# A change to a kernel

A Trainium2 kernel in Tile. Each change is traced through the code before it is run; then its result is given, and at the end why.

## The inputs

From the reference program:

~~~python
D_MODEL = 1024
BATCH = 1
SEQ = 1024
DEPTH = 1
DEC_BATCH = 8
DEC_SEQ = 16
PAST_LEN = 512
CHUNK = 64
EPS = 1e-6
SSD_HEADS = 16
SSD_HEAD_DIM = 64
D_SSM = SSD_HEADS * SSD_HEAD_DIM
SSD_GROUPS = 2
D_STATE = 128
CONV_W = 4
D_CONV = D_SSM + 2 * SSD_GROUPS * D_STATE
FOX_HEADS = 8
FOX_HEAD_DIM = 64
D_FOX = FOX_HEADS * FOX_HEAD_DIM
Q_BLOCK = 128
D_MIX = D_SSM + D_FOX
SPLIT_SIZES = (D_SSM, D_CONV, SSD_HEADS, D_FOX, D_FOX, D_FOX, FOX_HEADS)
D_IN_PROJ = sum(SPLIT_SIZES)
D_FF = 4 * D_MODEL
kernel_name = "hybrid_ssd_fox_streaming_step"
_first_inputs = setup_inputs
_narrow_inputs = setup_inputs
~~~

The reference program's inputs, by name, type and shape:

~~~text
x_prompt: float32 [1, 1024, 1024]
x_sample: float32 [8, 16, 1024]
cache_k: float32 [1, 8, 512, 8, 64]
cache_v: float32 [1, 8, 512, 8, 64]
cache_logf: float32 [1, 8, 512, 8]
state_ssm: float32 [1, 8, 16, 64, 128]
state_conv: float32 [1, 8, 3, 1536]
norm1_w: float32 [1, 1024]
w_in: float32 [1, 1024, 4120]
conv_w: float32 [1, 4, 1536]
conv_b: float32 [1, 1536]
dt_bias: float32 [1, 16]
A_log: float32 [1, 16]
D_skip: float32 [1, 16]
ssd_norm_w: float32 [1, 1024]
f_bias: float32 [1, 8]
q_norm_w: float32 [1, 64]
k_norm_w: float32 [1, 64]
w_out: float32 [1, 1536, 1024]
norm2_w: float32 [1, 1024]
w_up: float32 [1, 1024, 4096]
w_down: float32 [1, 4096, 1024]
~~~

## The kernel

This version passes the check below. Parts that the changes do not touch are left out, as marked.

~~~python
from contextlib import ExitStack, contextmanager
import concourse.bass as bass
import concourse.tile as tile
from concourse import mybir
F32 = mybir.dt.float32
BF16 = mybir.dt.bfloat16
F32R = mybir.dt.float32r
I32 = mybir.dt.int32
AF = mybir.ActivationFunctionType
ALU = mybir.AluOpType
AX = mybir.AxisListType
PSUM = bass.MemoryType.PSUM
DRAM = bass.MemoryType.DRAM
P = 128
D_MODEL = 1024
SEQ = 1024
NB = 8
TS = 16
PAST = 512
T = SEQ + NB * TS
NT = T // P
NTP = SEQ // P
TB = 384
NTB = T // TB
KD = D_MODEL // P
HS = 16
HF = 8
DF = 4096
EPS = 1e-6
NEG = -1e30
NS = 2
MS = 5
NX = 5
MA = 2
MB = 0
FS = 6.0
M1 = 7
GS = 1
GB = 2
MY = 2
SB = 4
XB = 1
UT = "dumc"
DT = "so"
class Parts:
    def __init__(self, hi, lo):
        self.hi, self.lo = hi, lo
    def __getitem__(self, i):
        part, k = i
        return self.hi[:, k] if part == 0 else self.lo[k // 2][:, k % 2]
class Trunk:
    def __init__(self, nc, tc, I, O):
        self.nc, self.tc, self.I, self.O = nc, tc, I, O
        self.n = 0
    def pool(self, name, bufs=1, side="left", space=None):
        kw = dict(name=name, bufs=bufs, reuse_waits="tile")
        if space is not None:
            kw["space"] = space
        else:
            kw["side"] = side
        g = self.tc.tile_pool(**kw)
        return g
    def t(self, pool, shape, dt, tag, bufs=None):
        self.n += 1
        kw = {} if bufs is None else {"bufs": bufs}
        return pool.tile(shape, dt, tag=tag, name=f"{tag}_{self.n}", **kw)
    def psum(self, tag):
        if tag == "t" and self.turn:
            tag = self.turn[0]
            self.turn = self.turn[::-1]
        return self.t(self.pp[tag], [P, 512], F32, tag)
    @contextmanager
    def later(self, by=1000000):
        self.tc.cur_priority += by
        try:
            yield
        finally:
            self.tc.cur_priority -= by
    def rsqrt(self, pool, v, out, n):
        nc = self.nc
        ti = self.t(pool, [P, n], I32, "rs_i")
        y = self.t(pool, [P, n], F32, "rs_y")
        a = self.t(pool, [P, n], F32, "rs_a")
        xh = self.t(pool, [P, n], F32, "rs_x")
        nc.vector.tensor_scalar(ti, v.bitcast(I32), 1, None, op0=ALU.logical_shift_right)
        nc.vector.tensor_scalar(y.bitcast(I32), ti, -1.0, float(0x5F3759DF), op0=ALU.mult, op1=ALU.add)
        nc.vector.tensor_scalar(xh, v, -0.5, None, op0=ALU.mult)
        for it in range(3):
            nc.vector.tensor_tensor(a, y, y, op=ALU.mult)
            nc.vector.tensor_tensor(a, a, xh, op=ALU.mult)
            nc.vector.scalar_tensor_tensor(out if it == 2 else y, a, 1.5, y, op0=ALU.add, op1=ALU.mult)
    def split(self, src, n, raw_pool, pool, tag, bufs, lo="v"):
        nc = self.nc
        raw = self.t(raw_pool, [P, n], F32, "wraw")
        nc.sync.dma_start(raw, src)
        w = self.t(pool, [P, 2, n], F32R, tag, bufs)
        nc.scalar.activation(w[:, 0, :], raw, AF.Copy)
        eng = nc.vector if lo == "v" else nc.gpsimd
        eng.tensor_tensor(w[:, 1, :], raw, w[:, 0, :].bitcast(F32), op=ALU.subtract)
        return w
    def mm(self, out, lhsT, rhs, start, stop):
        self.nc.tensor.matmul(out, lhsT, rhs, start=start, stop=stop)
    def consts(self):
        nc, I = self.nc, self.I
# ... lines 105 to 112 left out
        ones = c["ones"] = onesr.bitcast(F32)
        nc.scalar.activation(self.t(p, [P, 1], F32, "act"), ones[:, 0:1], AF.Copy)
        ident = c["ident"] = self.t(p, [P, P], F32, "ident")
        nc.gpsimd.affine_select(ident, ones, pattern=[[-1, P]], compare_op=ALU.is_equal,
                                fill=0.0, base=0, channel_multiplier=1)
# ... lines 118 to 126 left out
        nc.gpsimd.affine_select(tri, ones, pattern=[[1, P]], compare_op=ALU.is_ge,
                                fill=0.0, base=0, channel_multiplier=-1)
        sl = c["sl"] = self.t(p, [P, P], F32, "sl")
        nc.gpsimd.affine_select(sl, ones, pattern=[[-1, P]], compare_op=ALU.is_gt,
                                fill=0.0, base=0, channel_multiplier=1)
        bon = c["bon"] = self.t(self.cp, [P, P], F32, "bon")
        nc.gpsimd.affine_select(bon, ones, pattern=[[-TS, NB], [0, TS]], compare_op=ALU.is_ge,
                                fill=0.0, base=0, channel_multiplier=1)
# ... lines 135 to 139 left out
    def params(self):
        nc, I, cp = self.nc, self.I, self.cp
        nc.sync.dma_start(self.bias24, I["bias24"].partition_broadcast(P))
        self.dsk = self.t(cp, [P, 8], F32, "dsk")
        nc.sync.dma_start(self.dsk, I["dsk"])
        self.snw = self.t(cp, [P, 8], F32, "snw")
        nc.sync.dma_start(self.snw, I["snw"])
        nc.vector.tensor_scalar(self.snw, self.snw, 0.5, None, op0=ALU.mult)
        self.w2 = self.t(self.cp0, [P, KD], F32, "w2")
        nc.sync.dma_start(self.w2, I["n2w"])
    def hi_tile(self, tb, dt):
        return self.t(self.xa if tb == 0 else self.xp, [P, KD, TB], dt, f"xh{tb}", 1)
    def lo_tile(self, tb, i, dt):
        return self.t(self.xa if tb == 0 else self.xp, [P, 2, TB], dt, f"xl{tb}{i}", 1)
    def load_x(self, tb, pr):
        nc, I = self.nc, self.I
# ... lines 156 to 174 left out
        ps = self.psum("t")
# ... lines 176 to 180 left out
        self.rsqrt(pr, v, r, 3)
    def bcast_tok(self, pool, r, out, tag="t", dg=None):
        nc = self.nc
        rp = self.t(pool, [P, 2, 3], F32R, "rp", 1)
        nc.vector.tensor_copy(rp[:, 0], r)
        nc.vector.tensor_tensor(rp[:, 1], r, rp[:, 0].bitcast(F32), op=ALU.subtract)
        ps = self.psum(tag)
        for i in range(2):
            d = self.t(pool, [P, 3, P], F32R, "diag", 2) if dg is None else dg[i]
            nc.vector.tensor_tensor(d, self.c["ident"].unsqueeze(1).to_broadcast([P, 3, P]),
                                    rp[:, i].bitcast(F32).unsqueeze(2).to_broadcast([P, 3, P]), op=ALU.mult)
            self.mm(ps[:, :TB], self.c["onesr"], d.rearrange("p a b -> p (a b)"), i == 0, i == 1)
        nc.scalar.activation(out, ps[:, :TB], AF.Copy)
    def qkv(self):
        nc, I, O, c = self.nc, self.I, self.O, self.c
        dp = self.dp
# ... lines 197 to 295 left out
    def gates(self):
        nc, I, O, c = self.nc, self.I, self.O, self.c
        with self.pool("g1", 1) as p:
            N = NT * 24
# ... lines 300 to 323 left out
    def scans(self):
        nc, I, c = self.nc, self.I, self.c
        cp, dp = self.cp, self.dp
        with self.pool("sc1", 1) as p:
# ... lines 328 to 416 left out
            nc.sync.dma_start(self.nckTd, nT)
    def put_row(self, k, r, src):
        d = {"q1": self.QS, "k1": self.KS}.get(k)
        if d is None:
            d = self.rows[k][:, r, :, :]
        else:
            d = d[:, d.shape[1] - 4 + r, :].rearrange("h (i t) -> h i t", t=P)
        self.nc.sync.dma_start(d.rearrange("h i t -> i h t"), src)
    def product(self, ps, ws, xh):
        for k in range(KD):
            w = ws[k // 4]
            o = (k % 4) * P
            self.mm(ps[:, :TB], w[:, 0, o:o + P], xh[0, k], k == 0, False)
            self.mm(ps[:, :TB], w[:, 0, o:o + P], xh[1, k], False, False)
            self.mm(ps[:, :TB], w[:, 1, o:o + P], xh[0, k], False, k == KD - 1)
    def dense_in(self, order):
        nc, I, O, c = self.nc, self.I, self.O, self.c
        p = self.dtmp
        for cb in order:
# ... lines 436 to 472 left out
            yield 11.7
    def dense_z(self, tbs):
        nc, I = self.nc, self.I
        for cb in range(8):
# ... lines 477 to 492 left out
        for w, src in (("k", self.KS[2 * g + h]), ("q", self.QS[2 * g + h])):
# ... lines 494 to 508 left out
    def fox_max(self):
# ... lines 510 to 520 left out
        for g in range(4):
            for h in range(2):
                r = self.fox_operands(g, h, 1, p, 1)
                for bank in (((0, 0), (2, 0)), ((1, 0), (5, 1)), ((3, 0),), ((4, 0),), ((4, 1), (6, 1)),
# ... lines 525 to 528 left out
                    for i, a in bank:
                        W = (i + 1) * P
# ... lines 531 to 550 left out
        nc.vector.tensor_tensor(nm, m.unsqueeze(2).to_broadcast([P, 64, 2]), nm, op=ALU.subtract)
# ... lines 552 to 570 left out
    def fox_prompt(self):
# ... lines 572 to 574 left out
        for g in range(4):
# ... lines 576 to 599 left out
            for h in range(2):
                x, y = slice(64 * h, 64 * h + 64), slice(64 - 64 * h, 128 - 64 * h)
                r, v = ops[h], vs[h]
                for a in range(2):
                    o, li = ol[a][:, 0], ol[a][:, 1]
                    po = self.psum("mo"[a])
                    J = 4 * a + 4
# ... lines 607 to 639 left out
    def fox_sample(self):
        nc, I, c = self.nc, self.I, self.c
        p = self.fsp
        if True:
# ... lines 644 to 677 left out
            for b in range(NB):
# ... lines 679 to 684 left out
                D = self.t(p, [P, PAST + P], F32, "D")
# ... lines 686 to 730 left out
    def ssd_load(self, g, ch, sx, nb):
        nc, p = self.nc, self.sp
        acsT = self.acsTd.rearrange("(c h) t -> c h t", h=HS)
        M = self.t(p, [P, 8, P], F32, "M", 3)
        nc.sync.dma_start(M, acsT[ch, 8 * g:8 * g + 8, :].partition_broadcast(P))
        bt = self.t(p, [P, P], F32, "bt", 2)
        nc.sync.dma_start(bt, self.bcD[g][ch])
        ct = self.t(self.sps if sx else p, [P, P], F32, "ct" + sx, nb)
        nc.sync.dma_start(ct, self.bcD[2 + g][ch])
        x = self.t(p, [P, 4, P], F32, "x", 2)
        nc.sync.dma_start(x, self.xD[g][ch].rearrange("b p t -> p b t"))
        return M, bt, ct, x
    def ssd_diag(self, g, ch, sx, nb, st=None):
# ... lines 744 to 746 left out
        E = None
        if smp:
            E = self.t(self.sps, [P, 4, P], F32, "E" + sx, nb)
# ... lines 750 to 764 left out
        ps = self.psum("c")
# ... lines 766 to 771 left out
        nc.vector.tensor_tensor(M, M, cb.unsqueeze(1).to_broadcast([P, 8, P]), op=ALU.mult)
        ps = self.psum("t")
# ... lines 774 to 781 left out
        pd = self.psum("o")
# ... lines 783 to 796 left out
        nc, O, p = self.nc, self.O, self.sp
# ... lines 798 to 811 left out
    def ssd_sample(self):
        nc, I, O, c, p = self.nc, self.I, self.O, self.c, self.sps
        fl = lambda a: a.rearrange("p a b -> p (a b)")
        for g in range(2):
            y, ct, E, bk, xt = self.ssd_diag(g, NTP, "s", 1)
            D = self.t(self.dp, [NB, 4, TS, 640], F32, f"xbD{g}")
# ... lines 818 to 828 left out
            for q in range(2):
# ... lines 830 to 848 left out
                for i in range(4):
                    b = 4 * q + i
                    if b % 2 == 0:
                        S = self.t(p, [P, 640], F32R, "xb", XB)
# ... lines 853 to 866 left out
        tb, o = ch // 3, (ch % 3) * P
# ... lines 868 to 884 left out
        rv = self.t(p, [P, 6], F32, "rv", 1)
        v = self.t(p, [P, 6], F32, "v", 1)
        ps = self.psum(tag)
# ... lines 888 to 905 left out
    def out_ssd(self, tb):
        nc = self.nc
        mx = self.ms[tb]
        if tb == 1:
            x2 = Parts(self.hi_tile(0, F32), [self.lo_tile(0, i, F32) for i in range(4)])
            self.x2 = [None] + [[x2[part, k] for k in range(KD)] for part in range(2)]
        for m in range(KD):
            xx = self.t(self.dz, [P, TB], F32, "zr", 2) if tb == 0 else self.x2[tb][m]
            nc.sync.dma_start(xx, self.I["xT"][tb, :, m, :])
            ps = self.psum("d")
            for g in range(2):
# ... lines 917 to 924 left out
            if tb == 0:
                nc.scalar.dma_start(self.x2d[m], xx)
    def out_fox(self):
        nc = self.nc
        p = self.n2p
        n = 0
        mf = []
        for tb in range(NTB):
            tags = (("ka1", "kb1", "qa1"), ("qb1", "eh", "eh"), ("eh", "eh", "ol", "ol"))[tb]
            mf.append([])
            for k, tag in enumerate(tags):
                f = F32 if tag == "ol" else F32R
                m = self.t(self.fx2 if tag[1:] in ("a1", "b1") else self.fxp, [P, 2, 512], f, tag, {"eh": 4, "ol": 2}.get(tag, 1))
                m = m[:, :, 0:P if k == 3 else TB]
                src = self.mFd[k][tb][:, :, TB - P:TB] if k == 3 else self.mFd[k][tb]
                nc.sync.dma_start(m if tag == "ol" else m.bitcast(F32), src)
                mf[tb].append([(m.bitcast(F32R) if tag == "ol" else m, 0)])
        a, b = self.mo
        mf[0].append([(a[:, :, 0:TB], 0)])
        mf[1].append([(a[:, :, TB:512], 0), (b[:, :, 0:256], 128)])
        mf[2][3].insert(0, (b[:, :, 256:512], 0))
        mf[2][3][1] = (mf[2][3][1][0], 256)
        accs = [self.t(self.mtp, [P, TB], F32, f"rb{tb}", 1) for tb in range(2)]
        accs.append(self.t(self.mtp, [P, 2, TB], F32, "sq", 1)[:, 0])
        for m in range(KD):
            w = self.split(self.I["wof"][m], 512, self.wr, self.wp, "w", 4, "v")
            w2 = self.w2[:, m:m + 1]
            for tb in range(NTB):
                xx, xw, acc = self.x2[tb][m], self.xw[tb], accs[tb]
                if tb == 0:
                    nc.sync.dma_start(xx, self.x2d[m])
                ps = self.psum("dsducd"[n % 6])
                n += 1
                for k in range(4):
                    o = k * P
                    for i, (x, t) in enumerate(mf[tb][k]):
                        out = ps[:, t:t + x.shape[2]]
                        self.mm(out, w[:, 0, o:o + P], x[:, 0, :], k == 0, False)
                        self.mm(out, w[:, 0, o:o + P], x[:, 1, :], False, False)
                        self.mm(out, w[:, 1, o:o + P], x[:, 0, :], False, k == 3 and i == len(mf[tb][k]) - 1)
                nc.vector.tensor_tensor(xx, ps[:, :TB], xx, op=ALU.add)
                nc.scalar.activation(xw[:, 0, m, :], xx, AF.Copy, scale=w2)
                nc.vector.scalar_tensor_tensor(xw[:, 1, m, :], xx, w2, xw[:, 0, m, :].bitcast(F32),
                                               op0=ALU.mult, op1=ALU.subtract)
                if m == 0:
                    nc.scalar.activation(acc, xx, AF.Square)
                else:
                    sq = self.t(self.mtp, [P, 4, P], F32, "z", 2).rearrange("p a b -> p (a b)")[:, 0:TB]
                    nc.scalar.activation(sq, xx, AF.Square)
                    nc.gpsimd.tensor_tensor(acc, acc, sq, op=ALU.add)
        for tb in range(NTB):
            ps = self.psum("tos"[tb])
            for j in range(3):
                self.mm(ps[:, j:j + 1], accs[tb][:, j * P:(j + 1) * P], self.c["ones"][:, 0:1], True, True)
            v = self.t(p, [P, 3], F32, "n2v", 2)
            rv = self.t(p, [P, 3], F32, "n2r", 2)
            nc.vector.tensor_scalar(v, ps[:, 0:3], 1.0 / D_MODEL, EPS, op0=ALU.mult, op1=ALU.add)
            self.rsqrt(p, v, rv, 3)
            self.bcast_tok(p, rv, self.r2b[:, tb * TB:(tb + 1) * TB], "tos"[tb])
    def mlp(self):
        nc, I, O = self.nc, self.I, self.O
        NG = DF // 512
        wp, wr = self.wp, self.wr
        with self.pool("mh", 6) as hp, self.pool("mt", 2) as p:
            hid = {}
            def up(f):
                ws = [self.split(I["wu"][f, :, i * 512:(i + 1) * 512], 512, wr, wp, "w", 4) for i in range(2)]
                h = hid[f] = self.t(hp, [P, 2, T], F32R, "h")
                for tb in range(NTB):
                    ps = self.psum(UT[(3 * f + tb) % len(UT)])
                    xw = self.xw[tb]
                    for k in range(KD):
                        o = (k % 4) * P
                        w = ws[k // 4]
                        self.mm(ps[:, :TB], w[:, 0, o:o + P], xw[:, 0, k, :], k == 0, False)
                        self.mm(ps[:, :TB], w[:, 0, o:o + P], xw[:, 1, k, :], False, False)
                        self.mm(ps[:, :TB], w[:, 1, o:o + P], xw[:, 0, k, :], False, k == KD - 1)
                    ts = slice(tb * TB, (tb + 1) * TB)
                    r = self.t(p, [P, TB], F32, "r")
                    nc.vector.tensor_tensor(r, ps[:, :TB], self.r2b[:, ts], op=ALU.mult)
                    nc.vector.scalar_tensor_tensor(r, r, 0.0, r, op0=ALU.max, op1=ALU.mult)
                    nc.scalar.activation(h[:, 0, ts], r, AF.Copy)
                    nc.gpsimd.tensor_tensor(h[:, 1, ts], r, h[:, 0, ts].bitcast(F32), op=ALU.subtract)
            def down(g):
                for m in range(KD):
                    w = self.split(I["wd"][g, :, m * 512:(m + 1) * 512], 512, wr, wp, "w", 4)
                    for tb in range(NTB):
                        ts = slice(tb * TB, (tb + 1) * TB)
                        ps = self.psum(DT[(3 * m + tb) % len(DT)])
                        for k in range(4):
                            o = k * P
                            h = hid[4 * g + k]
                            self.mm(ps[:, :TB], w[:, 0, o:o + P], h[:, 0, ts], k == 0, False)
                            self.mm(ps[:, :TB], w[:, 0, o:o + P], h[:, 1, ts], False, False)
                            self.mm(ps[:, :TB], w[:, 1, o:o + P], h[:, 0, ts], False, k == 3)
                        xx = self.x2[tb][m]
                        nc.vector.tensor_tensor(xx, ps[:, :TB], xx, op=ALU.add)
                        if g == NG - 1:
                            nc.sync.dma_start(O["yT"][m * P:(m + 1) * P, ts], xx)
                for k in range(4):
                    del hid[4 * g + k]
            for f in range(4):
                up(f)
            for g in range(NG):
                if g + 1 < NG:
                    up(4 * g + 4)
                    up(4 * g + 5)
                down(g)
                if g + 1 < NG:
                    up(4 * g + 6)
                    up(4 * g + 7)
    def beside(self, a, b, n):
        for _ in a:
            for _ in range(n):
                next(b, None)
            yield
    def weave(self, dense, chain):
        for _ in chain:
            pass
        with self.later():
            for _ in dense:
                pass
    def build(self):
        nc, tc, I, O = self.nc, self.tc, self.I, self.O
        from itertools import chain
        with ExitStack() as es:
            self.cp0 = es.enter_context(self.pool("const0"))
            c1 = ExitStack()
            self.cp = cp = c1.enter_context(self.pool("const1", 1, "right"))
            self.dp = dp = es.enter_context(self.tc.tile_pool(name="dram", bufs=1, space=DRAM))
            pb = es.enter_context(self.pool("psb", 2, space=PSUM))
            s3, s12 = ExitStack(), ExitStack()
            pt = s3.enter_context(self.pool("pst", 1, space=PSUM))
            self.turn = "tc"
            pc = s12.enter_context(self.pool("psc", 2, space=PSUM))
            self.pp = {"d": pb, "t": pt, "c": pt, "s": pc, "o": pc}
            ld = lambda pl, nm, shape, src: (lambda t: (nc.sync.dma_start(t, src), t)[1])(self.t(pl, shape, F32, nm))
# ... lines 1062 to 1066 left out
            self.decs = self.t(cp, [P, NB, HS], F32, "decs")
            self.xD = [self.t(dp, [NT, 4, P, P], F32, f"xD{g}") for g in range(2)]
            self.zD = [[self.t(dp, [3, 4, P, P], F32, f"zD{g}{tb}") for tb in range(NTB)] for g in range(2)]
            self.bcD = [self.t(dp, [NT, P, P], F32, f"bcD{g}") for g in range(4)]
            self.x2d = [self.t(dp, [P, TB], F32, f"x2d{m}") for m in range(KD)]
            self.yD = [[self.t(dp, [P, 4, P], F32, f"yD{g}{ch}") for ch in range(NT)] for g in range(2)]
            self.ms, self.sq, self.mo = {}, {}, []
            self.mFd = [[self.t(dp, [P, 2, TB], F32, f"mFd{g}{tb}") for tb in range(NTB)] for g in range(4)]
            ws, xs = ExitStack(), ExitStack()
            self.wp = ws.enter_context(self.pool("w", 4, "right"))
            self.wr = ws.enter_context(self.pool("wr", 3, "right"))
            self.xa = ws.enter_context(self.pool("xa", 1, "right"))
            self.xp = xs.enter_context(self.pool("xh", 1, "right"))
            self.r1b = self.t(self.xp, [P, T], F32, "r1b")
            self.cF = self.t(cp, [P, NTP, HF], F32, "cF")
            self.nlc = self.t(cp, [P, NTP, HF], F32, "nlc")
            self.qkTd = self.t(dp, [P, 2, 4, P], F32, "qkTd")
# ... lines 1084 to 1149 left out
            def some_fox(step):
                while step > 0:
                    u = next(fp, None)
                    if u is None:
                        break
                    step -= u
# ... lines 1156 to 1163 left out
            with self.later():
                for tb in range(NTB):
                    self.out_ssd(tb)
            fr_.close()
            p4.close()
            xs.close()
            x2p = ws.enter_context(self.pool("x2", 1, "right"))
            x20 = self.t(x2p, [P, KD, TB], F32, "x20")
            self.x2[0] = [x20[:, k] for k in range(KD)]
            xwp = ws.enter_context(self.pool("xw", 1, "right"))
            self.xw = [self.t(xwp, [P, 2, KD, TB], F32R, f"xw{tb}") for tb in range(NTB)]
            self.r2b = self.t(xwp, [P, T], F32, "r2b")
            with self.pool("n2", 1) as self.n2p:
                with self.later():
                    self.out_fox()
            fx_.close()
            mt.close()
            with self.later():
                self.mlp()
            ws.close()
            c1.close()
            s3.close()
def layout(inp):
    import numpy as np
    g = {k: np.asarray(v) for k, v in inp.items()}
    a = {}
    x = np.concatenate([g["x_prompt"].reshape(SEQ, D_MODEL), g["x_sample"].reshape(NB * TS, D_MODEL)], 0)
    a["xT"] = x.T.reshape(KD, P, NTB, TB).transpose(2, 1, 0, 3)
    w = g["w_in"][0]
    oz, oc, od, oq, ok, ov, of = 0, 1024, 2560, 2576, 3088, 3600, 4112
    gs = []
    for i in range(4):
        cols = [w[:, o + i * P:o + (i + 1) * P] for o in (oq, ok, ov)]
        if i == 0:
            cols = [w[:, od:od + 16], w[:, of:of + 8]] + cols
        m = np.concatenate(cols, 1)
        gs.append(m.reshape(KD, P, -1).transpose(1, 0, 2).reshape(P, -1))
    a["wq0"] = gs[0]
    a["wq"] = np.stack(gs[1:])
    ch = w[:, :2560].reshape(KD, P, 20, P).transpose(2, 1, 0, 3)
    a["wch"] = ch.reshape(20, P, KD * P)
    a["n1w"] = g["norm1_w"][0].reshape(KD, P).T
    a["qkw"] = np.stack([g["q_norm_w"][0], g["k_norm_w"][0]])
    wo = g["w_out"][0].reshape(12, P, KD, P).transpose(2, 1, 0, 3)
    a["wof"] = wo[:, :, 8:].reshape(KD, P, -1)
    a["wos"] = wo[:, :, :8].reshape(KD, P, -1)
    a["wu"] = g["w_up"][0].reshape(KD, P, DF // P, P).transpose(2, 1, 0, 3).reshape(DF // P, P, -1)
    a["wd"] = g["w_down"][0].reshape(DF // 512, 4, P, KD, P).transpose(0, 2, 3, 1, 4).reshape(DF // 512, P, -1)
    a["n2w"] = g["norm2_w"][0].reshape(KD, P).T
    a["alog"] = g["A_log"][0]
    a["clf"] = g["cache_logf"][0].reshape(NB, 4, P, HF).transpose(2, 1, 0, 3).reshape(P, 4, NB * HF)
    a["ckT"] = g["cache_k"][0].reshape(NB, PAST, 4, P).transpose(0, 3, 2, 1)
    a["cv"] = g["cache_v"][0].reshape(NB, 4, P, 512).transpose(0, 2, 1, 3)
    a["ssT"] = g["state_ssm"][0].reshape(NB, 1024, P).transpose(0, 2, 1)
    a["sconv"] = g["state_conv"][0].reshape(NB, 3, 12, P).transpose(3, 2, 0, 1)
    a["cw"] = g["conv_w"][0].reshape(4, 12, P).transpose(2, 1, 0)
    a["cb"] = g["conv_b"][0].reshape(12, P).T
    a["dsk"] = np.repeat(g["D_skip"][0], 64).reshape(8, P).T
    a["snw"] = g["ssd_norm_w"][0].reshape(8, P).T
    a["bias24"] = np.concatenate([g["dt_bias"][0], g["f_bias"][0]])
    return {k: np.ascontiguousarray(v) for k, v in a.items()}
OUTS = {"yT": (D_MODEL, T), "kx": (NT, P, 512), "vx": (NT, P, 512), "lf": (P, NT, HF), "pssm": (P, 1024),
        "sssm": (NB, P, 1024), "pconv": (P, 12, 3), "sconv_o": (P, 12, NB, 3)}
def kernel(**inputs):
# ... lines 1228 to 1232 left out
    I = {k: nc.dram_tensor("in_" + k, v.shape, mybir.dt.from_np(v.dtype), kind="ExternalInput").ap()
         for k, v in arrays.items()}
    O = {k: nc.dram_tensor("out_" + k, s, F32, kind="ExternalOutput").ap() for k, s in OUTS.items()}
# ... lines 1236 to 1254 left out
~~~

## The check

Each version is built for the chip and then run in the instruction-level simulator with its race detector on. The run must end, and the outputs must be finite and agree with the reference within bounds. A version can fail by a data race, a semaphore race, a deadlock, NaN or inf, wrong values, a read of memory that it has not written, or a refusal by the build. The simulator fills memory that was never written with NaN and refuses most reads of bytes that still belong to an earlier tile. Tile gives a tile its slot at its first write; tiles of one tag take their slots in the order in which the code first writes them, while other ready work may be reordered; a deadlock over slots is found when the kernel is built.

## Change 1, to the kernel above

~~~diff
--- before.py
+++ after.py
@@ -40,8 +40,10 @@
 MY = 2
 SB = 4
 XB = 1
-UT = "dumc"
-DT = "so"
+NF = DF // 256
+TC = T // 4
+NC = 2
+ORDER = (1, 2, 5, 6, 7, 3, 4)
 class Parts:
     def __init__(self, hi, lo):
         self.hi, self.lo = hi, lo
@@ -907,7 +909,8 @@
         nc = self.nc
         mx = self.ms[tb]
         if tb == 1:
-            x2 = Parts(self.hi_tile(0, F32), [self.lo_tile(0, i, F32) for i in range(4)])
+            self.x21, self.x22 = self.hi_tile(0, F32), [self.lo_tile(0, i, F32) for i in range(4)]
+            x2 = Parts(self.x21, self.x22)
             self.x2 = [None] + [[x2[part, k] for k in range(KD)] for part in range(2)]
         for m in range(KD):
             xx = self.t(self.dz, [P, TB], F32, "zr", 2) if tb == 0 else self.x2[tb][m]
@@ -926,7 +929,6 @@
                 nc.scalar.dma_start(self.x2d[m], xx)
     def out_fox(self):
         nc = self.nc
-        p = self.n2p
         n = 0
         mf = []
         for tb in range(NTB):
@@ -946,93 +948,328 @@
         mf[2][3][1] = (mf[2][3][1][0], 256)
         accs = [self.t(self.mtp, [P, TB], F32, f"rb{tb}", 1) for tb in range(2)]
         accs.append(self.t(self.mtp, [P, 2, TB], F32, "sq", 1)[:, 0])
-        for m in range(KD):
-            w = self.split(self.I["wof"][m], 512, self.wr, self.wp, "w", 4, "v")
-            w2 = self.w2[:, m:m + 1]
-            for tb in range(NTB):
-                xx, xw, acc = self.x2[tb][m], self.xw[tb], accs[tb]
-                if tb == 0:
-                    nc.sync.dma_start(xx, self.x2d[m])
-                ps = self.psum("dsducd"[n % 6])
-                n += 1
-                for k in range(4):
-                    o = k * P
-                    for i, (x, t) in enumerate(mf[tb][k]):
-                        out = ps[:, t:t + x.shape[2]]
-                        self.mm(out, w[:, 0, o:o + P], x[:, 0, :], k == 0, False)
-                        self.mm(out, w[:, 0, o:o + P], x[:, 1, :], False, False)
-                        self.mm(out, w[:, 1, o:o + P], x[:, 0, :], False, k == 3 and i == len(mf[tb][k]) - 1)
-                nc.vector.tensor_tensor(xx, ps[:, :TB], xx, op=ALU.add)
-                nc.scalar.activation(xw[:, 0, m, :], xx, AF.Copy, scale=w2)
-                nc.vector.scalar_tensor_tensor(xw[:, 1, m, :], xx, w2, xw[:, 0, m, :].bitcast(F32),
-                                               op0=ALU.mult, op1=ALU.subtract)
-                if m == 0:
-                    nc.scalar.activation(acc, xx, AF.Square)
+        for tbs in ((0, 1), (2,)):
+            for m in range(KD):
+                w = self.split(self.I["wof"][m], 512, self.wr, self.wp, "w", 4, "v")
+                for tb in tbs:
+                    xx, acc = self.x2[tb][m], accs[tb]
+                    if tb == 0:
+                        nc.sync.dma_start(xx, self.x2d[m])
+                    ps = self.psum("dsducd"[n % 6])
+                    n += 1
+                    for k in range(4):
+                        o = k * P
+                        for i, (x, t) in enumerate(mf[tb][k]):
+                            out = ps[:, t:t + x.shape[2]]
+                            self.mm(out, w[:, 0, o:o + P], x[:, 0, :], k == 0, False)
+                            self.mm(out, w[:, 0, o:o + P], x[:, 1, :], False, False)
+                            self.mm(out, w[:, 1, o:o + P], x[:, 0, :], False, k == 3 and i == len(mf[tb][k]) - 1)
+                    with self.later(-1010000):
+                        r = self.t(self.mtp, [P, 4, P], F32, "my", 2).rearrange("p a b -> p (a b)")[:, 0:TB]
+                        nc.vector.tensor_tensor(r, ps[:, :TB], xx, op=ALU.add)
+                        nc.gpsimd.dma_start(self.x2r[m][:, tb * TB:(tb + 1) * TB], r)
+                        nc.scalar.activation(xx, r, AF.Copy, scale=self.w2[:, m:m + 1])
+                        if m == 0:
+                            nc.scalar.activation(acc, r, AF.Square)
+                        else:
+                            sq = self.t(self.mtp, [P, 4, P], F32, "z", 2).rearrange("p a b -> p (a b)")[:, 0:TB]
+                            nc.scalar.activation(sq, r, AF.Square)
+                            nc.vector.tensor_tensor(acc, acc, sq, op=ALU.add)
+            with self.later(-1010000):
+                self.norm2(tbs, accs)
+            if tbs[0] == 0:
+                self.XA = {i: self.block("A", i) for i in (1, 2, 3, 0)}
+                for i in (1, 2, 0, 3):
+                    self.operand("A", i, self.XA[i])
+    def norm2(self, tbs, accs):
+        nc, p = self.nc, self.mtp
+        N = 3 * len(tbs)
+        ps = self.psum("t" if N == 6 else "o")
+        for n, tb in enumerate(tbs):
+            for j in range(3):
+                self.mm(ps[:, 3 * n + j:3 * n + j + 1], accs[tb][:, j * P:(j + 1) * P], self.c["ones"][:, 0:1], True, True)
+        v = self.t(p, [P, 6], F32, "v", 1)[:, 0:N]
+        rv = self.t(p, [P, 6], F32, "rv", 1)[:, 0:N]
+        nc.vector.tensor_scalar(v, ps[:, 0:N], 1.0 / D_MODEL, EPS, op0=ALU.mult, op1=ALU.add)
+        self.rsqrt(p, v, rv, N)
+        for n, tb in enumerate(tbs):
+            rb = self.t(p, [P, TB], F32, f"rb{tb % 2}", 1)
+            self.bcast_tok(p, rv[:, 3 * n:3 * n + 3], rb, "omm"[tb],
+                           [self.t(p, [P, 4, P], F32R, x, 2)[:, 0:3] for x in ("z", "my")])
+            a, e = slice(0, TC), slice(TC, TB)
+            xs = self.x22 if tb == 2 else [(self.x20, self.x21)[tb][:, 2 * i:2 * i + 2] for i in range(4)]
+            for i in range(4):
+                nc.vector.tensor_tensor(xs[i][:, :, a], xs[i][:, :, a], rb[:, a].unsqueeze(1).to_broadcast([P, 2, TC]),
+                                        op=ALU.mult)
+            for i in range(4):
+                nc.vector.tensor_tensor(self.g3[:, 2 * i:2 * i + 2, (TB - TC) * tb:(TB - TC) * (tb + 1)], xs[i][:, :, e],
+                                        rb[:, e].unsqueeze(1).to_broadcast([P, 2, TB - TC]), op=ALU.mult)
+    def pieces(self, part, half, c):
+        if (part, c) == ("B", 0):
+            return [self.x22[2 * half + i][:, :, 0:TC] for i in range(2)]
+        x = {("A", 0): self.x20, ("A", 1): self.x21, ("B", 1): self.g3}[part, c]
+        return [x[:, 4 * half + 2 * i:4 * half + 2 * i + 2, 0:TC] for i in range(2)]
+    def block(self, part, i):
+        return self.t(self.xap if part == "A" else self.xbp, [P, 2, 4, TC], F32R, f"X{part}{i or 4}")
+    def operand(self, part, i, X):
+        nc = self.nc
+        b11, b12 = self.pieces(part, 0, 0), self.pieces(part, 0, 1)
+        b21, b22 = self.pieces(part, 1, 0), self.pieces(part, 1, 1)
+        src, minus = {1: (b11, None), 2: (b21, None), 0: (b12, None), 3: (b22, None),
+                      5: (b11, (b12, b11)), 6: (b11, (b22, b11)), 7: (b12, (b22, b12)), 4: (b21, (b21, b11))}[i]
+        for j in range(2):
+            if minus is not None:
+                nc.vector.tensor_tensor(src[j], minus[0][j], minus[1][j], op=ALU.subtract)
+            hi, lo = X[:, 0, 2 * j:2 * j + 2], X[:, 1, 2 * j:2 * j + 2]
+            nc.scalar.activation(hi, src[j], AF.Copy)
+            nc.vector.tensor_tensor(lo, src[j], hi.bitcast(F32), op=ALU.subtract)
+    def bank2(self):
+        return self.t(self.pd, [P, 2, 512], F32, "D", 4)
+    def raws(self, load, n):
+        a = {}
+        for ij, pool, tag in ((0, self.wr, "wraw"), (1, self.wr, "wraw"), (2, self.wr, "wraw"), (3, self.wr2, "a22")):
+            a[ij] = self.t(pool, [P, 512], F32, tag)[:, 0:n]
+            nc = self.nc
+            nc.sync.dma_start(a[ij], load(ij))
+        return a[0], a[1], a[2], a[3]
+    def parts(self, src, n):
+        nc = self.nc
+        w = self.t(self.wp, [P, 2, 512], F32R, "w", 4)
+        nc.scalar.activation(w[:, 0, 0:n], src, AF.Copy)
+        nc.vector.tensor_tensor(w[:, 1, 0:n], src, w[:, 0, 0:n].bitcast(F32), op=ALU.subtract)
+        return w
+    def weights(self, load, n):
+        a11, a12, a21, a22 = self.raws(load, n)
+        v = self.nc.vector
+        yield 1, self.parts(a11, n)
+        yield 2, self.parts(a12, n)
+        s1 = self.t(self.wr2, [P, 512], F32, "s1", 1)[:, 0:n]
+        v.tensor_tensor(s1, a21, a22, op=ALU.add)
+        yield 5, self.parts(s1, n)
+        s2 = self.t(self.wr2, [P, 512], F32, "s2", 1)[:, 0:n]
+        v.tensor_tensor(s2, s1, a11, op=ALU.subtract)
+        yield 6, self.parts(s2, n)
+        v.tensor_tensor(a21, a11, a21, op=ALU.subtract)
+        yield 7, self.parts(a21, n)
+        v.tensor_tensor(a12, a12, s2, op=ALU.subtract)
+        yield 3, self.parts(a12, n)
+        yield 4, self.parts(a22, n)
+    def strassen(self, load, nk, rhs, ev, after=None):
+        for i, w in self.weights(load, nk * P):
+            ps = self.bank2()
+            for part in range(2):
+                for k in range(nk):
+                    hi, lo = rhs(i, part, k)
+                    o = slice(k * P, (k + 1) * P)
+                    out = ps[:, part, 0:TC]
+                    self.mm(out, w[:, 0, o], hi, k == 0, False)
+                    self.mm(out, w[:, 0, o], lo, False, False)
+                    self.mm(out, w[:, 1, o], hi, False, k == nk - 1)
+            ev(i, ps[:, :, 0:TC])
+            if after is not None:
+                after(i)
+    def squared(self, h):
+        nc = self.nc
+        nc.scalar.activation(h, h, AF.Relu)
+        nc.scalar.activation(h, h, AF.Square)
+    def hidden_out(self, f, hb, ts, n):
+        nc = self.nc
+        put = lambda slot, x: nc.gpsimd.dma_start(self.Hd[f][:, slot], x)
+        sub = lambda o, a, b: nc.vector.tensor_tensor(o, a, b, op=ALU.subtract)
+        H = lambda b: hb[:, b]
+        if n == 0:
+            put(0, H(0))
+        elif n == 3:
+            put(2, H(3))
+        elif n == 1:
+            sub(ts[0], H(1), H(0))
+            put(3, ts[0])
+            sub(ts[1], H(3), ts[0])
+            put(4, ts[1])
+            sub(ts[2], H(3), H(1))
+            put(5, ts[2])
+        else:
+            put(1, H(2))
+            sub(ts[3], H(2), ts[1])
+            put(6, ts[3])
+    def up_plain(self, f, A, B):
+        nc, I = self.nc, self.I
+        hb = self.t(self.xbp, [P, 4, 2, TC], F32, "XB7")
+        if f == 0:
+            ts = self.t(self.xbp, [P, 4, 2, TC], F32, "XB6")
+        else:
+            ts = self.t(self.xa, [P, 4, 2, TB], F32, "xh0", 1)[:, :, :, 0:TC]
+        a = [self.parts(x, 512) for x in self.raws(lambda ij: I["wu"][f, ij], 512)]
+        for part, X in enumerate((A, B)):
+            for n, (row, col) in enumerate(((0, 0), (0, 1), (1, 1), (1, 0))):
+                if n % 2 == 0:
+                    banks = self.bank2()
+                ps = banks[:, n % 2, 0:TC]
+                for half in range(2):
+                    w, x = a[2 * row + half], X[((1, 2), (0, 3))[col][half]]
+                    for k in range(4):
+                        o = slice(k * P, (k + 1) * P)
+                        self.mm(ps, w[:, 0, o], x[:, 0, k], half == 0 and k == 0, False)
+                        self.mm(ps, w[:, 0, o], x[:, 1, k], False, False)
+                        self.mm(ps, w[:, 1, o], x[:, 0, k], False, half == 1 and k == 3)
+                h = hb[:, 2 * row + col, part]
+                nc.scalar.activation(h, ps, AF.Relu)
+                nc.scalar.activation(h, h, AF.Square)
+        for n in (0, 3, 1, 2):
+            self.hidden_out(f, hb, [ts[:, j] for j in range(4)], n)
+    def up(self, f):
+        nc, I = self.nc, self.I
+        if f % 2 == 0:
+            hb = self.t(self.x2p, [P, 4, 2, TB], F32, "x20")[:, :, :, 0:TC]
+        else:
+            hb = self.t(self.xa, [P, 4, 2, TB], F32, "xh0", 1)[:, :, :, 0:TC]
+        ts = [self.lo_tile(0, j, F32)[:, :, 0:TC] for j in range(4)]
+        add = lambda o, a, b: nc.vector.tensor_tensor(o, a, b, op=ALU.add)
+        h = [hb[:, b] for b in range(4)]
+        def done(n):
+            self.squared(h[n])
+            self.hidden_out(f, hb, ts, n)
+        def ev(i, ps):
+            if i == 1:
+                nc.scalar.activation(h[0], ps, AF.Copy)
+                nc.scalar.activation(h[1], ps, AF.Copy)
+            elif i == 2:
+                add(h[0], ps, h[0])
+                done(0)
+            elif i == 5:
+                nc.scalar.activation(h[3], ps, AF.Copy)
+            elif i == 6:
+                add(h[1], ps, h[1])
+            elif i == 7:
+                add(h[2], ps, h[1])
+                add(h[1], h[1], h[3])
+                add(h[3], h[3], h[2])
+                done(3)
+            elif i == 3:
+                add(h[1], ps, h[1])
+                done(1)
+            else:
+                add(h[2], ps, h[2])
+                done(2)
+        def rhs(i, part, k):
+            x = (self.XA, self.XB)[part][i]
+            return x[:, 0, k], x[:, 1, k]
+        self.strassen(lambda ij: I["wu"][f, ij], 4, rhs, ev)
+    def mlp(self):
+        XA, XB = self.XA, {}
+        self.XB = XB
+        for i in (1, 2, 0, 3):
+            XB[i] = self.block("B", i)
+            self.operand("B", i, XB[i])
+        self.up_plain(0, XA, XB)
+        for i in (5, 6, 7):
+            XA[i] = self.block("A", i)
+            self.operand("A", i, XA[i])
+        self.up_plain(1, XA, XB)
+        XA[4] = self.block("A", 4)
+        self.operand("A", 4, XA[4])
+        for i in (5, 6, 7, 4):
+            XB[i] = self.block("B", i)
+            self.operand("B", i, XB[i])
+        for f in range(NC, NF):
+            self.up(f)
+    def hidden(self, f, i):
+        n = 7 * (f % 4) + ORDER.index(i)
+        n = (0, 1, 14, 15, 2, 3, 16, 17, 8, 9, 26, 27, 10, 11, 24, 25, 12, 13, 22, 23, 4, 5, 18, 19, 6, 7, 20, 21)[n]
+        h = self.hs[f, i] = self.H[n]()
+        self.nc.gpsimd.dma_start(h[:, 1].bitcast(F32), self.Hd[f][:, (1, 2, 3, 5, 6, 7, 4).index(i)])
+    def hidden_parts(self, f, i):
+        nc = self.nc
+        self.parted.add((f, i))
+        h = self.hs[f, i]
+        raw = h[:, 1].bitcast(F32)
+        nc.scalar.activation(h[:, 0], raw, AF.Copy)
+        nc.vector.tensor_tensor(h[:, 1], raw, h[:, 0].bitcast(F32), op=ALU.subtract)
+    def yrows(self, q, x):
+        y = self.y[q]
+        for r in range(2):
+            v = x(2 * q + r).rearrange("p (b t) -> p b t", t=TB)
+            for c, d, o in ((0, v[:, 0, 0:TC], y[:, r, 0, 0]), (0, v[:, 2, 0:TC], y[:, r, 0, 1]),
+                            (1, v[:, 1, 0:TC], y[:, r, 1, 0]),
+                            (1, v[:, :, TC:TB], y[:, r, 1, 1].rearrange("p (b t) -> p b t", t=TB - TC))):
+                yield r, c, d, o
+    def load_y(self, q):
+        for r, c, d, o in self.yrows(q, lambda m: self.x2r[m]):
+            self.nc.sync.dma_start(o, d)
+    def down(self, q, fs, first, last, after):
+        nc, O = self.nc, self.O
+        y, a2 = self.y[q], self.a2[q]
+        add = lambda o, a: nc.vector.tensor_tensor(o, a, o, op=ALU.add)
+        two = lambda a: a.unsqueeze(1).to_broadcast([P, 2, 2, TC])
+        def out(r0, c0):
+            if last:
+                for r, c, d, o in self.yrows(q, lambda m: O["yT"][m * P:(m + 1) * P, :]):
+                    if (r, c) == (r0, c0):
+                        nc.sync.dma_start(d, o)
+        def ev(i, ps):
+            if i == 1:
+                add(y[:, 0, 0], ps)
+                if first:
+                    nc.scalar.activation(a2, ps, AF.Copy)
                 else:
-                    sq = self.t(self.mtp, [P, 4, P], F32, "z", 2).rearrange("p a b -> p (a b)")[:, 0:TB]
-                    nc.scalar.activation(sq, xx, AF.Square)
-                    nc.gpsimd.tensor_tensor(acc, acc, sq, op=ALU.add)
-        for tb in range(NTB):
-            ps = self.psum("tos"[tb])
-            for j in range(3):
-                self.mm(ps[:, j:j + 1], accs[tb][:, j * P:(j + 1) * P], self.c["ones"][:, 0:1], True, True)
-            v = self.t(p, [P, 3], F32, "n2v", 2)
-            rv = self.t(p, [P, 3], F32, "n2r", 2)
-            nc.vector.tensor_scalar(v, ps[:, 0:3], 1.0 / D_MODEL, EPS, op0=ALU.mult, op1=ALU.add)
-            self.rsqrt(p, v, rv, 3)
-            self.bcast_tok(p, rv, self.r2b[:, tb * TB:(tb + 1) * TB], "tos"[tb])
-    def mlp(self):
-        nc, I, O = self.nc, self.I, self.O
-        NG = DF // 512
-        wp, wr = self.wp, self.wr
-        with self.pool("mh", 6) as hp, self.pool("mt", 2) as p:
-            hid = {}
-            def up(f):
-                ws = [self.split(I["wu"][f, :, i * 512:(i + 1) * 512], 512, wr, wp, "w", 4) for i in range(2)]
-                h = hid[f] = self.t(hp, [P, 2, T], F32R, "h")
-                for tb in range(NTB):
-                    ps = self.psum(UT[(3 * f + tb) % len(UT)])
-                    xw = self.xw[tb]
-                    for k in range(KD):
-                        o = (k % 4) * P
-                        w = ws[k // 4]
-                        self.mm(ps[:, :TB], w[:, 0, o:o + P], xw[:, 0, k, :], k == 0, False)
-                        self.mm(ps[:, :TB], w[:, 0, o:o + P], xw[:, 1, k, :], False, False)
-                        self.mm(ps[:, :TB], w[:, 1, o:o + P], xw[:, 0, k, :], False, k == KD - 1)
-                    ts = slice(tb * TB, (tb + 1) * TB)
-                    r = self.t(p, [P, TB], F32, "r")
-                    nc.vector.tensor_tensor(r, ps[:, :TB], self.r2b[:, ts], op=ALU.mult)
-                    nc.vector.scalar_tensor_tensor(r, r, 0.0, r, op0=ALU.max, op1=ALU.mult)
-                    nc.scalar.activation(h[:, 0, ts], r, AF.Copy)
-                    nc.gpsimd.tensor_tensor(h[:, 1, ts], r, h[:, 0, ts].bitcast(F32), op=ALU.subtract)
-            def down(g):
-                for m in range(KD):
-                    w = self.split(I["wd"][g, :, m * 512:(m + 1) * 512], 512, wr, wp, "w", 4)
-                    for tb in range(NTB):
-                        ts = slice(tb * TB, (tb + 1) * TB)
-                        ps = self.psum(DT[(3 * m + tb) % len(DT)])
-                        for k in range(4):
-                            o = k * P
-                            h = hid[4 * g + k]
-                            self.mm(ps[:, :TB], w[:, 0, o:o + P], h[:, 0, ts], k == 0, False)
-                            self.mm(ps[:, :TB], w[:, 0, o:o + P], h[:, 1, ts], False, False)
-                            self.mm(ps[:, :TB], w[:, 1, o:o + P], h[:, 0, ts], False, k == 3)
-                        xx = self.x2[tb][m]
-                        nc.vector.tensor_tensor(xx, ps[:, :TB], xx, op=ALU.add)
-                        if g == NG - 1:
-                            nc.sync.dma_start(O["yT"][m * P:(m + 1) * P, ts], xx)
-                for k in range(4):
-                    del hid[4 * g + k]
-            for f in range(4):
-                up(f)
-            for g in range(NG):
-                if g + 1 < NG:
-                    up(4 * g + 4)
-                    up(4 * g + 5)
-                down(g)
-                if g + 1 < NG:
-                    up(4 * g + 6)
-                    up(4 * g + 7)
+                    add(a2, ps)
+            elif i == 2:
+                add(y[:, 0, 0], ps)
+                out(0, 0)
+            elif i == 5:
+                add(y[:, :, 1], two(ps))
+            elif i == 6:
+                add(a2, ps)
+                if last:
+                    add(y[:, 0, 1], a2)
+                    add(y[:, 1], two(a2))
+            elif i == 7:
+                add(y[:, 1], two(ps))
+                out(1, 1)
+            elif i == 3:
+                add(y[:, 0, 1], ps)
+                out(0, 1)
+            else:
+                add(y[:, 1, 0], ps)
+                out(1, 0)
+        def rhs(i, part, k):
+            h = self.hs[fs[k], i]
+            assert (fs[k], i) in self.parted, (q, fs, fs[k], i)
+            return h[:, 0, part], h[:, 1, part]
+        ks = slice(fs[0] * P, (fs[-1] + 1) * P)
+        self.strassen(lambda ij: self.I["wd"][q, ij, :, ks], len(fs), rhs, ev, after)
+    def mlp_down(self):
+        self.hs = {}
+        steps = [(0, 0, 1), (1, 0, 2), (2, 0, 3), (3, 0, 3), (0, 2, 4), (1, 3, 5), (2, 4, 6), (3, 4, 7), (0, 5, 8), (1, 6, 9),
+                 (2, 7, 10), (3, 8, 11), (0, 9, 12), (1, 10, 13), (2, 11, 13), (3, 12, 15), (0, 13, 15), (1, 14, 15), (2, 14, 15)]
+        end = {f: n for n, (q, a, b) in enumerate(steps) for f in range(a, b + 1)}
+        self.load_y(0)
+        for f in range(4):
+            for i in ORDER:
+                self.hidden(f, i)
+        begin = {f: min(n for n, (q, a, b) in enumerate(steps) if a <= f <= b) for f in range(NF)}
+        coming = [(f, i) for f in (2, 3) for i in ORDER]
+        self.parted = set()
+        for i in ORDER:
+            for f in range(2):
+                self.hidden_parts(f, i)
+        wait = []
+        for n, (q, a, b) in enumerate(steps):
+            if n < 3:
+                self.load_y(n + 1)
+            def after(i):
+                wait.append([])
+                for f in range(NF - 4):
+                    if end[f] == n:
+                        self.hidden(f + 4, i)
+                        wait[-1].append((f + 4, i))
+                if len(wait) > 4:
+                    coming.extend(wait.pop(0))
+                coming.sort(key=lambda fi: (begin[fi[0]], ORDER.index(fi[1])))
+                for _ in range(2 if len(coming) > 3 else 1):
+                    if coming:
+                        self.hidden_parts(*coming.pop(0))
+            self.down(q, list(range(a, b + 1)), n < 4, b == NF - 1, after)
     def beside(self, a, b, n):
         for _ in a:
             for _ in range(n):
@@ -1050,10 +1287,10 @@
         with ExitStack() as es:
             self.cp0 = es.enter_context(self.pool("const0"))
             c1 = ExitStack()
-            self.cp = cp = c1.enter_context(self.pool("const1", 1, "right"))
+            self.cp = cp = c1.enter_context(self.pool("const1", 1))
             self.dp = dp = es.enter_context(self.tc.tile_pool(name="dram", bufs=1, space=DRAM))
-            pb = es.enter_context(self.pool("psb", 2, space=PSUM))
-            s3, s12 = ExitStack(), ExitStack()
+            sb, s3, s12 = ExitStack(), ExitStack(), ExitStack()
+            pb = sb.enter_context(self.pool("psb", 2, space=PSUM))
             pt = s3.enter_context(self.pool("pst", 1, space=PSUM))
             self.turn = "tc"
             pc = s12.enter_context(self.pool("psc", 2, space=PSUM))
@@ -1068,14 +1305,16 @@
             self.xD = [self.t(dp, [NT, 4, P, P], F32, f"xD{g}") for g in range(2)]
             self.zD = [[self.t(dp, [3, 4, P, P], F32, f"zD{g}{tb}") for tb in range(NTB)] for g in range(2)]
             self.bcD = [self.t(dp, [NT, P, P], F32, f"bcD{g}") for g in range(4)]
+            self.x2r = [self.t(dp, [P, T], F32, f"x2r{m}") for m in range(KD)]
+            self.Hd = [self.t(dp, [P, 7, 2, TC], F32, f"Hd{f}") for f in range(NF)]
             self.x2d = [self.t(dp, [P, TB], F32, f"x2d{m}") for m in range(KD)]
             self.yD = [[self.t(dp, [P, 4, P], F32, f"yD{g}{ch}") for ch in range(NT)] for g in range(2)]
             self.ms, self.sq, self.mo = {}, {}, []
             self.mFd = [[self.t(dp, [P, 2, TB], F32, f"mFd{g}{tb}") for tb in range(NTB)] for g in range(4)]
-            ws, xs = ExitStack(), ExitStack()
+            ws, xas, xs = ExitStack(), ExitStack(), ExitStack()
             self.wp = ws.enter_context(self.pool("w", 4, "right"))
             self.wr = ws.enter_context(self.pool("wr", 3, "right"))
-            self.xa = ws.enter_context(self.pool("xa", 1, "right"))
+            self.xa = xas.enter_context(self.pool("xa", 1, "right"))
             self.xp = xs.enter_context(self.pool("xh", 1, "right"))
             self.r1b = self.t(self.xp, [P, T], F32, "r1b")
             self.cF = self.t(cp, [P, NTP, HF], F32, "cF")
@@ -1167,22 +1406,42 @@
             fr_.close()
             p4.close()
             xs.close()
-            x2p = ws.enter_context(self.pool("x2", 1, "right"))
-            x20 = self.t(x2p, [P, KD, TB], F32, "x20")
-            self.x2[0] = [x20[:, k] for k in range(KD)]
-            xwp = ws.enter_context(self.pool("xw", 1, "right"))
-            self.xw = [self.t(xwp, [P, 2, KD, TB], F32R, f"xw{tb}") for tb in range(NTB)]
-            self.r2b = self.t(xwp, [P, T], F32, "r2b")
-            with self.pool("n2", 1) as self.n2p:
-                with self.later():
-                    self.out_fox()
+            self.x2p = xas.enter_context(self.pool("x2", 1, "right"))
+            self.x20 = self.t(self.x2p, [P, KD, TB], F32, "x20")
+            self.x2[0] = [self.x20[:, k] for k in range(KD)]
+            self.g3 = self.t(self.x2p, [P, KD, TC], F32, "g3")
+            xo, xb = ExitStack(), ExitStack()
+            self.xap = xo.enter_context(self.pool("XA", 1, "right"))
+            with self.later():
+                self.out_fox()
             fx_.close()
             mt.close()
+            c1.close()
+            s3.close()
+            sb.close()
+            self.pd = es.enter_context(self.pool("psD", 4, space=PSUM))
+            self.wr2 = es.enter_context(self.pool("wr2", 2))
+            self.xbp = xb.enter_context(self.pool("XB", 1))
             with self.later():
                 self.mlp()
+            xb.close()
+            xo.close()
+            xas.close()
+            yp = xo.enter_context(self.pool("Y", 1, "right"))
+            self.y, self.a2 = {}, {}
+            for q, a in ((3, 3), (2, 2), (None, 1), (1, 0), (0, None)):
+                if q is not None:
+                    self.y[q] = self.t(yp, [P, 2, 2, 2, TC], F32, f"y{q}")
+                if a is not None:
+                    self.a2[a] = self.t(yp, [P, 2, TC], F32, f"a2{a}")
+            hr = xo.enter_context(self.pool("HR", 1, "right"))
+            hl = xb.enter_context(self.pool("HL", 1))
+            self.H = [lambda n=n: self.t(hr if n < 14 else hl, [P, 2, 2, TC], F32R, f"H{n}") for n in range(28)]
+            with self.later():
+                self.mlp_down()
+            xb.close()
+            xo.close()
             ws.close()
-            c1.close()
-            s3.close()
 def layout(inp):
     import numpy as np
     g = {k: np.asarray(v) for k, v in inp.items()}
@@ -1207,8 +1466,8 @@
     wo = g["w_out"][0].reshape(12, P, KD, P).transpose(2, 1, 0, 3)
     a["wof"] = wo[:, :, 8:].reshape(KD, P, -1)
     a["wos"] = wo[:, :, :8].reshape(KD, P, -1)
-    a["wu"] = g["w_up"][0].reshape(KD, P, DF // P, P).transpose(2, 1, 0, 3).reshape(DF // P, P, -1)
-    a["wd"] = g["w_down"][0].reshape(DF // 512, 4, P, KD, P).transpose(0, 2, 3, 1, 4).reshape(DF // 512, P, -1)
+    a["wu"] = g["w_up"][0].reshape(2, 4, P, 2, NF, P).transpose(4, 3, 0, 2, 1, 5).reshape(NF, 4, P, 512)
+    a["wd"] = g["w_down"][0].reshape(2, NF, P, 4, 2, P).transpose(3, 4, 0, 2, 1, 5).reshape(4, 4, P, NF * P)
     a["n2w"] = g["norm2_w"][0].reshape(KD, P).T
     a["alog"] = g["A_log"][0]
     a["clf"] = g["cache_logf"][0].reshape(NB, 4, P, HF).transpose(2, 1, 0, 3).reshape(P, 4, NB * HF)
~~~

### Trace

1. The diff in order.
 - Constants: NF=16, TC=288, NC=2, ORDER.
 - `out_ssd`: names x21 (tag xh0) and x22 (xl00..xl03).
 - `out_fox`: two passes, (0,1) then (2,); r in tag "my"; x2r written to DRAM; xx scaled by w2; acc on VectorE.
 - `norm2`, `pieces`, `block`, `operand`: normalise and build the XA/XB blocks.
 - `bank2`: a PSUM tile of 2 banks, 4 buffers. `raws`/`parts`/`weights`/`strassen`: weights in wraw, a22, s1, s2, w.
 - `up_plain`, `up`, `hidden_out`: hidden operands to Hd. `mlp_down`: tags H0..H27, y, a2.
 - `build`: const1 to the left, pb into `sb`, new pools. `layout`: wu and wd regrouped.

2. Layout of wu. `reshape(2, 4, P, 2, NF, P).transpose(4, 3, 0, 2, 1, 5)` gives f, row half, D half, partition, k, column. So ij = 2*row+half, as `a[2 * row + half]` takes it, with 4*128=512 columns. For wd the order is q, r, DF half, partition, f, column; ij = 2r+half, and output row block m=2q+r is what `yrows` passes. Both agree.

3. Is the token partition consistent? x20, x21, x22 hold columns 0:288 of tb 0, 1, 2; g3 takes 96 from each, 3*96=288. `pieces` gives A=(tb0, tb1) and B=(tb2, g3). `yrows` maps c0 to v[:,0] and v[:,2], c1 to v[:,1] and the 288:384 tails. The same four pieces, and 4*288=1152.

4. Algebra of the seven products. Weights: s1=a21+a22, s2=s1-a11, a11-a21, a12-s2. Operands in place: 5 makes b11:=b12-b11, 6 makes b11:=b22-b11, 7 makes b12:=b22-b12, 4 makes b21:=b21-b11, the negative of the usual t4, and is added. In `up`: h0=P1+P2; at 6 h1=P1+P6; at 7 h2=P7+h1, h1+=P5, h3=P5+h2; then h1+=P3, h2+=P4. These are c11, c12, c21, c22. `hidden_out` slots hold b11, b21, b22, t1, t2, b22-b12, b21-t2, and `(1, 2, 3, 5, 6, 7, 4).index(i)` selects them in that order.

5. `down`: P5 goes to column 1 of both rows, P7 to both columns of row 1, and a2 sums P1+P6 over the chunks, added once when `last`. Coverage of f: q0 is 0-1, 2-4, 5-8, 9-12, 13-15; q1 0-2, 3-5, 6-9, 10-13, 14-15; q2 0-3, 4-6, 7-10, 11-13, 14-15; q3 0-3, 4-7, 8-11, 12-15. Each ends at 15 once, and the four first steps have n<4. Each `out` follows that block's last add.

6. Are old tiles overwritten too soon? `block` gives i=0 and i=4 the tag X*4; XA[0] is last read in up_plain(1), before XA[4] is written. up_plain(0) uses XB7 and XB6 as scratch; both are remade for B operands 6 and 7 only after up_plain(1). up_plain(1) puts ts in xh0, over x21: A operands 5, 6, 7 precede it, and operand 4 touches only b21 and b11, both in x20. up(2) takes x20 and xl00..03 after A4 and all B operands. Every reuse follows the last read in code.

7. Accumulator reuse: rb0 and rb1 are accs, then become the broadcast rows. The `ones` matmuls read both accs before the first new rb is written, and accs[2] lives in "sq". In `norm2` of pass 2, rb0 is taken again after its multiplies. No accumulator is lost. The dg tiles z and my are cut to [P,3,P], which `bcast_tok` writes. x2r receives r before the scaling, so the residual is unscaled.

8. Does the assertion in `down` hold? After n0, 14 coming items shrink by 2 while more than 3 remain: 14,12,10,8,6,4,2,1, so f2 is complete; n1's first call does the last of f3. At n3, f4 and f5 load and become coming four calls later: c5 does (4,1), c6 (4,2), c7 (4,5) and (5,1). In n4 product 1 finds (4,1); c1 does (4,6), c2 (4,7), c3 (4,3), c4 (4,4), each ahead of its product; f5 finishes at c6. In n5 f6 finishes at c6; f7 finishes in n6 at c6. From n7, f8 loads: three are done in n7, then 6, 7, 3, 4 at c1..c4 of n8, before positions 4..7 need them. f9..f13 repeat this, f14 has a spare step, f15 is loaded at n14 for n15. The assertion never fires.

9. Slots of H: the 28-entry list is a permutation of 0..27, so f and f+4 share a slot for one i. `after(i)` follows product i of step end[f], so the reload follows its last matmul in code, and Tile orders the WAR. The split of raw in place writes the F32R half from an equal-address F32 view, elementwise; the last writer before the matmul is VectorE into F32R.

10. PSUM: [P,2,512] F32 is 4 KiB, two banks; 4 buffers are all 8. Part 0 and part 1 are separate banks, so their start matmuls do not clear each other, as in the Trainium skill's PSUM page a zero region lies within one bank. Outputs are 288 columns. In `up_plain`, n=0 and 1 share a pair but not a bank. s3 and `sb` close first; where the omitted "u" and "m" pools are entered is not printed.

11. SBUF during `mlp`, bytes per partition, taking "wraw" as 512 wide: right w 16384, wr 6144, xa 24576, x2 21504, XA 7*9216=64512, together 133120; left XB 64512, wr2 8192, const0 unknown. Sum 205824 against about 208 KiB = 212992, so 7168 remain for const0, whose printed tiles are w2 and probably some 512-byte ones. `mlp_down`: Y 46080, HR 64512, with w and wr again 133120; HL 64512. In out_fox the right side is 133120, where the old w, wr, xa, x2 and xw made 137728. const1 changes side and now closes before `mlp`, and the left pools above it visible here, fx_ and mt, close first.

12. Slots and operands: up_plain holds four w tiles, exactly 4 buffers; wraw has three live and three slots, first written in code order. PSUM operands go only to VectorE and ScalarE, one per instruction; GpSimd only issues DMA. `two(ps)` is three free dimensions. No cycle appears.

13. Weighing: no certain fault was found. The riskiest new access is the hidden operand read in `down`, closed by `assert (fs[k], i) in self.parted` and the count in step 8. What remains is space for const0 and the unprinted PSUM pools. The forecast is a pass.

Verdict before the run: it passes the check (chance of passing: 77 in 100).

### Result

The version passed the check. It also gave the right result on a Trainium2 chip.

## Why change 1 passed

A near version read memory that it had not written, or went out of bounds:

~~~text
RuntimeError: Attempt to read data for sbuf tensor H15_2515_15241 (id: 1789) accessed memory that's potentially conflicting with
  - H15_2410_14442 (line 68, 
~~~

From that version to this one:

~~~diff
--- before.py
+++ after.py
@@ -1181,4 +1181,5 @@
     def hidden_parts(self, f, i):
         nc = self.nc
+        self.parted.add((f, i))
         h = self.hs[f, i]
         raw = h[:, 1].bitcast(F32)
@@ -1234,4 +1235,5 @@
         def rhs(i, part, k):
             h = self.hs[fs[k], i]
+            assert (fs[k], i) in self.parted, (q, fs, fs[k], i)
             return h[:, 0, part], h[:, 1, part]
         ks = slice(fs[0] * P, (fs[-1] + 1) * P)
@@ -1246,8 +1248,10 @@
             for i in ORDER:
                 self.hidden(f, i)
+        begin = {f: min(n for n, (q, a, b) in enumerate(steps) if a <= f <= b) for f in range(NF)}
+        coming = [(f, i) for f in (2, 3) for i in ORDER]
+        self.parted = set()
         for i in ORDER:
             for f in range(2):
                 self.hidden_parts(f, i)
-        coming = [(f, i) for f in (2, 3) for i in ORDER]
         wait = []
         for n, (q, a, b) in enumerate(steps):
@@ -1262,5 +1266,6 @@
                 if len(wait) > 4:
                     coming.extend(wait.pop(0))
-                for _ in range(2 if len(coming) > 7 else 1):
+                coming.sort(key=lambda fi: (begin[fi[0]], ORDER.index(fi[1])))
+                for _ in range(2 if len(coming) > 3 else 1):
                     if coming:
                         self.hidden_parts(*coming.pop(0))
~~~

The easiest place to break was the split of a reloaded hidden block. `hidden` only DMAs into `h[:, 1]`; half 0 is written by `hidden_parts`, and `down` reads both. Two lines keep the split early enough: `coming.sort(key=lambda fi: (begin[fi[0]], ORDER.index(fi[1])))` and `2 if len(coming) > 3 else 1`.

The near version queued first in, first out, with `> 7`. Counting calls from 1, blocks 4 and 5 join from call 5 of n3. The splits go (4,1), (5,1), (4,2) in n3, then (5,2), (4,5), (5,5) in calls 1 to 3 of n4; at call 3 seven items wait, so only one is split. Product 6 of n4 then reads (4,6) unsplit. In `hidden`'s list index 3 holds 15, so f=4, i=6 is H15, as in the message; the older tile is likely (0,6). Half 0 still belonged to it.

Here (4,6) is split at call 1 of n4, three products early. The rule, that for most reads the bytes read must be written under that tile before the read, comes from the check's text and the message.

The trace in hindsight. The forecast was right. Step 8 decided it: the recount gives the same order, including f5 finished at call 6 of n4, f6 at call 6 of n5, f7 at call 6 of n6, three of f8 done in n7 and the other four in calls 1 to 4 of n8. The byte sums of step 11 (133120, 205824, 7168 left, 137728) and the permutation in step 9 also recount. Step 10's doubt about unprinted PSUM pools and step 11's guess about const0 rested on left-out lines; the passing build settles that both fit. The chip run is reported as right.

To carry over. When a reused tile is filled in two parts and the second part is queued, run the queue by hand against the consumer's steps, call by call, counting the order and the rate, to see that each part is written before its first read.
